# A change to a kernel

A Trainium2 kernel in raw Bass. Each change is traced through the code before it is run; then its result is given, and at the end why.

## The inputs

From the reference program:

~~~python
D_MODEL = 1024
BATCH = 1
SEQ = 1024
DEPTH = 1
MEM_LEN = 256
RW_HEADS = 8
RW_HEAD_DIM = 64
RW_WIDTH = RW_HEADS * RW_HEAD_DIM
DECAY_LORA = 64
AAA_LORA = 64
GATE_LORA = 128
RW_COLS = 3 * RW_WIDTH + DECAY_LORA + AAA_LORA + GATE_LORA
GN_EPS = 64e-5
ML_HEADS = 4
ML_HEAD_DIM = 128
ML_WIDTH = ML_HEADS * ML_HEAD_DIM
ML_CONV = 4
ML_CHUNK = 64
ML_COLS = 4 * ML_WIDTH + 2 * ML_HEADS
ML_NORM_EPS = 1e-6
IN_COLS = RW_COLS + ML_COLS + 2 * D_MODEL
D_FF = 2816
FFN_HALF = 0.5
XA_HEADS = 4
XA_HEAD_DIM = D_MODEL // XA_HEADS
NORM_EPS = 1e-5
kernel_name = "hybrid_rwkv7_mlstm_macaron_memxattn"
~~~

The reference program's inputs, by name, type and shape:

~~~text
x: float32 [1, 1024, 1024]
mem: float32 [1, 256, 1024]
ffn1_norm: float32 [1, 1024]
ffn1_w_gate: float32 [1, 1024, 2816]
ffn1_w_up: float32 [1, 1024, 2816]
ffn1_w_down: float32 [1, 2816, 1024]
mix_norm: float32 [1, 1024]
w_in: float32 [1, 1024, 5896]
rw_mu: float32 [1, 1792]
rw_w0: float32 [1, 512]
rw_w2: float32 [1, 64, 512]
rw_a0: float32 [1, 512]
rw_a2: float32 [1, 64, 512]
rw_g2: float32 [1, 128, 512]
rw_k_k: float32 [1, 512]
rw_k_a: float32 [1, 512]
rw_r_k: float32 [1, 8, 64]
rw_gn_w: float32 [1, 512]
rw_gn_b: float32 [1, 512]
ml_conv_w: float32 [1, 4, 1024]
ml_conv_b: float32 [1, 1024]
ml_i_b: float32 [1, 4]
ml_f_b: float32 [1, 4]
ml_norm: float32 [1, 512]
w_up_rw: float32 [1, 512, 1024]
w_up_ml: float32 [1, 512, 1024]
w_out: float32 [1, 1024, 1024]
xa_norm: float32 [1, 1024]
mem_norm: float32 [1, 1024]
xa_wq: float32 [1, 1024, 1024]
xa_wkv: float32 [1, 1024, 2048]
xa_wo: float32 [1, 1024, 1024]
ffn2_norm: float32 [1, 1024]
ffn2_w_gate: float32 [1, 1024, 2816]
ffn2_w_up: float32 [1, 1024, 2816]
ffn2_w_down: float32 [1, 2816, 1024]
final_norm: float32 [1024]
~~~

## The kernel

This version passes the check below. Parts that the changes do not touch are left out, as marked.

~~~python
from contextlib import ExitStack, nullcontext
import numpy as np
import concourse.bass as bass
from concourse import mybir
P = 128
D = 1024
T = 1024
KD = D // P
HALF = 512
NHALF = T // HALF
MEM = 256
FF = 2816
FFC = FF // P
FF_PARTS = (8, 8, 6)
SEG = 128
NSEG = T // SEG
NH = 8
HD = 64
RC = 4
MH = 4
XH = 4
RW_UNITS = 14
ML_UNITS = 16
LEVELS = 7
DEC = SEG + 1
# ... lines 26 to 29 left out
ML_SCALE = P ** -0.5
# ... lines 31 to 53 left out
class Steps:
    def __init__(self, sem, names):
        self.sem, self.names, self.n = sem, names, len(names)
        self.where = {name: k + 1 for k, name in enumerate(names)}
        self.next = 0
        assert len(self.where) == self.n
    def sig(self, name):
        assert self.names[self.next % self.n] == name, (name, self.names[self.next % self.n])
        self.next += 1
        return self.sem, 1
    def at(self, name, it):
        return self.sem, (it + 1) * self.n + self.where[name]
L_PE, L_ACT, L_POOL = ["lora"], ["th", "ad", "tw", "ta", "gt"], ["kkr", "sq"]
N_PE, N_ACT, N_DVE = ["ss"], ["lnn", "rinv"], ["ssc", "n1", "n2", "rin", "kk"]
SETS = ("a", "b")
MASKED = 4
LATE = {5: ["Mu"], 6: ["Mv"]}
# ... lines 71 to 79 stand in the diff
F_POOL = ["rk", "rkb", "kap", "rho"] + [f"am{n}{x}" for n in range(1, MASKED + 1) for x in SETS]
B_PE = ["U", "Y", "dS", "mean", "var"]
B_ACT = ["Un", "Y0", "Y1", "lnv", "rsv"]
B_DVE = ["dS", "S", "yc", "ve", "g1", "g2", "g3", "y1"]
# ... lines 84 to 91 stand in the diff
ROWS_SEQ, ROWS_ACT, FINAL_SEQ = 15, 3, 53
def layer_kernel(nc, a, out):
    ctx = ExitStack()
# ... lines 95 to 111 left out
    def place(group, after, name, shape, dt=F32):
        at = top.get(group, top[after] if after else base)
# ... lines 114 to 137 left out
    def inside(first, byte, name, shape, dt=F32):
        at = top[first] + byte
# ... lines 140 to 168 left out
    zs, loraw, lora, gsig = mix("zs", block(RW_UNITS)), mix("loraw", (P, 2, RC * P)), mix("lora", (P, SEG)), mix("gsig", (P, SEG))
    dec, cum = mix("dec", (P, RC, DEC)), mix("cum", (P, RC, DEC))
# ... lines 171 to 173 left out
    rho, gout, bv, btok, ktok, vtok, W1m = (mix(n) for n in ("rho", "gout", "bv", "btok", "ktok", "vtok", "W1m"))
    Uf, Mv, Mu = (mix(n, block(NH)) for n in ("Uf", "Mv", "Mu"))
    Zm, Un = mix("Zm", (P, NH, HD)), mix("Un", (P, NH, HD))
    St, S0s = mix("St", (P, RC, HD)), mix("S0s", (P, RC, HD))
    hend, pend = mix("hend", (P, RC, 1)), mix("pend", (P, RC, 1))
    Ys, ysq, yve, yrs, bvb = (mix(n) for n in ("Ys", "ysq", "yve", "yrs", "bvb"))
    ynw = ysq
    assert top["mix"] <= top["common"]
    Pp, Pi = mix("Pp", (P, RC, DEC)), mix("Pi", (P, RC, DEC))
# ... lines 183 to 185 left out
    Am, Bm = mix("Am", block(NH)), mix("Bm", block(NH))
    Ar, Ur, Tr, Wr, Qr = (mix(n, block(NH), F32R) for n in ("Ar", "Ur", "Tr", "Wr", "Qr"))
    AL = mix("AL", (P, 2, NH, SEG), F32R)
    zm = mix("zm", block(ML_UNITS))
    ab, tk = mix("ab", (P, 2, MH, SEG)), mix("tk", (P, 2, MH))
    Eb, Db, Pb, qe, kw, mktok, hm = (mix(n) for n in ("Eb", "Db", "Pb", "qe", "kw", "mktok", "hm"))
    nmt, aden, mve, mrs, mnw = (mix(n, (P, MH)) for n in ("nmt", "aden", "mve", "mrs", "mnw"))
    mst, mmv = mix("mst", (P, MH, 6)), mix("mmv", (P, MH, 2))
    mvx, CN = (mix(n, (P, MH, SEG + 1)) for n in ("mvx", "CN"))
# ... lines 195 to 218 left out
    G = [nc.alloc_psum_tensor(f"G{n}", [P, NHALF, HALF], F32) for n in range(4)]
    def flat(ap):
        return ap.rearrange("p a b -> p (a b)")
# ... lines 222 to 225 left out
    def vbc(name, width):
        return vec[:, VCOL[name]:VCOL[name] + RC].unsqueeze(2).to_broadcast([P, RC, width])
# ... lines 228 to 273 left out
    l_pe, l_act, l_pool = (Steps(sem(n), x) for n, x in (("l_pe", L_PE), ("l_act", L_ACT), ("l_pool", L_POOL)))
    f_pe, f_act, f_dve, f_pool = (Steps(sem(n), x) for n, x in (
        ("f_pe", F_PE), ("f_act", F_ACT), ("f_dve", F_DVE), ("f_pool", F_POOL)))
    b_pe, b_act, b_dve, b_pool = (Steps(sem(n), x) for n, x in (
        ("b_pe", B_PE), ("b_act", B_ACT), ("b_dve", B_DVE), ("b_pool", B_POOL)))
    m_pe, m_act, m_dve, m_pool = (Steps(sem(n), x) for n, x in (
# ... lines 280 to 283 left out
    zs_in, zm_in, rows_out, rows_in = sem("zs_in"), sem("zm_in"), sem("rows_out"), sem("rows_in")
# ... lines 285 to 291 left out
    for f in (1, 2):
# ... lines 293 to 296 left out
        first = 0
# ... lines 298 to 303 left out
        for names, n, tiles, first in stream:
# ... lines 305 to 325 left out
    def pipelined(eng, iteration, ahead=None):
# ... lines 327 to 337 left out
    def pairs_of(g):
        return g[:, :, 0:2 * (SEG + 1)].rearrange("p b (h v) -> p b h v", h=2)
    def bank_act(n):
        return G[n % 2]
    def bank_dve(n):
        return G[2 + n % 2]
    @block.sync
    def _(sp):
        def segment(ap, i):
# ... lines 347 to 353 stand in the diff
                cols = bass.ds(i * SEG, SEG)
                sp.dma_start(ab[:], rows_d[0:2, :, cols].unsqueeze(0).to_broadcast([P, 2, MH, SEG])).then_inc(rows_in, 16)
                sp.dma_start(tk[:], rows_d[2:4, :, cols].rearrange("k h t -> t k h"),
                             allow_slow_non_contiguous=True).then_inc(rows_in, 16)
                sp.wait_ge(*m_dve.at("y1", i - 1))
                sp.dma_start(zm[:], segment(zml_d, i)).then_inc(zm_in, 16)
        def mixers_io():
            sp.wait_ge(phase_end, 3 * MIX_FREE)
            for k, row in enumerate((arow, erow, grow, mrow)):
                sp.dma_start(rows_d[k], row[:]).then_inc(rows_out, 16)
            sp.wait_ge(rows_out, 4 * 16)
            sp.dma_start(uraw[:, 0, :], a["up"][0]).then_inc(raw_in[u0 % 2], 16)
            pipelined(sp, iteration)
            sp.wait_ge(*f_pe.at("gate", LAST))
        for names, n, tiles, first, u0 in runs():
            w, m = tiles * P, len(names)
            def load(k, name, idx, u):
                sp.wait_ge(split_made, u + (credit - 1))
                sp.dma_start(raw[:, k, 0:w], a[name][idx]).then_inc(raw_in[k], 16)
# ... lines 373 to 384 left out
    def _(pool):
# ... lines 386 to 389 left out
        tt = nc.gpsimd.tensor_tensor
# ... lines 391 to 397 left out
        def ahead(i):
            pool.wait_ge(zs_in, i * 16 + 16)
            tt(kk[:], zs[:, 4:8, :], vbc("rw_k_k", SEG), ALU.mult).then_inc(*l_pool.sig("kkr"))
            pool.wait_ge(*l_pool.at("kkr", i))
            tt(ksq[:], kk[:], kk[:], ALU.mult).then_inc(*l_pool.sig("sq"))
        def iteration(i, front, back, more=True):
            F, B, M = f_pool, b_pool, m_pool
            j = i - 1
            up = next(u for names, n, tiles, first, u in runs() if names == ["up"])
            def output():
                pool.wait_ge(*b_dve.at("y1", j))
                tt(Ys[:], Ys[:], vbc("rw_gn_w", SEG), ALU.mult).then_inc(*B.sig("y2"))
                pool.wait_ge(*B.at("y2", j))
                tt(Ys[:], Ys[:], bvb[:], ALU.add).then_inc(*B.sig("y3"))
                pool.wait_ge(*B.at("y3", j))
                tt(yres[:, RC:KD, bass.ds(j * SEG, SEG)], Ys[:], gout[:], ALU.mult).then_inc(*B.sig("y4"))
            if back:
                tt(bvb[:], bv[:], vbc("rw_gn_b", SEG), ALU.add).then_inc(*B.sig("bvb"))
            if front:
                pool.wait_ge(rows_in, i * 32 + 32)
                tt(ab[:, 0], ab[:, 0], copies(C_ADD, MH), ALU.add).then_inc(*M.sig("arg"))
                pool.wait_ge(*f_dve.at("kmod", i))
                tt(rkb[:], zs[:, 0:4, :], kmod[:], ALU.mult).then_inc(*F.sig("rk"))
                pool.wait_ge(*F.at("rk", i))
                tt(rkb[:], rkb[:], vbc("rw_r_k", SEG), ALU.mult).then_inc(*F.sig("rkb"))
                pool.wait_ge(*f_act.at("Pi", i))
                tt(kap[:], kmod[:], Pi[:, :, 1:DEC], ALU.mult).then_inc(*F.sig("kap"))
                pool.wait_ge(*b_pe.at("Y", j))
                tt(rho[:], zs[:, 0:4, :], Pp[:, :, 1:DEC], ALU.mult).then_inc(*F.sig("rho"))
            if not front:
                split_unit(up + 1, raw[:, (up + 1) % 2, :], whi[:, (up + 1) % 2, :], wlo[:, (up + 1) % 2, :])
            if back:
                pool.wait_ge(*b_dve.at("yc", j))
                tt(ysq[:], Ys[:], Ys[:], ALU.mult).then_inc(*B.sig("ysq"))
# ... lines 432 to 441 stand in the diff
                        pool.wait_ge(*f_dve.at(f"A{x}", i))
                    else:
                        pool.wait_ge(*f_pe.at(f"A0{x}" if n == 2 else f"W{n - 2}{x}", i))
# ... lines 445 to 454 stand in the diff
                split_unit(up, uraw[:, 0, :], uhi[:, 0, :], ulo[:, 0, :])
        nc.gpsimd.memset(zero[:], 0.0).then_inc(zero_made, 1)
        pool.wait_ge(zero_made, 1)
        for names, n, tiles, first, u0 in runs():
            w, total = tiles * P, n * len(names)
            def split(k, u, turn, behind=2, hi=None, lo=None):
# ... lines 461 to 464 left out
                nc.gpsimd.tensor_tensor(hi, raw[:, k, 0:w], zero[:].to_broadcast([P, w]),
                                        ALU.add).then_inc(hi_made, 1)
# ... lines 467 to 492 left out
    def _(pe):
# ... lines 494 to 580 left out
        def first(i):
            ahead(i)
            key_norms(i)
        def ahead(i):
            pe.wait_ge(*f_dve.at("Q", i - 1))
            pe.wait_ge(*l_act.at("ad", i))
            for r in range(RC):
                nc.tensor.matmul(G[1][:, 0, r * P:(r + 1) * P], loraw[0:HD, 0, r * P:(r + 1) * P], lora[0:HD, :],
                                 start=True, stop=True)
                last = nc.tensor.matmul(G[1][:, 1, r * P:(r + 1) * P], loraw[HD:P, 0, r * P:(r + 1) * P],
                                        lora[HD:P, :], start=True, stop=True)
            last.then_inc(*l_pe.sig("lora"))
        def iteration(i, front, back, more=True):
            F, B, M = f_pe, b_pe, m_pe
            j = i - 1
            g0, g1, g2, m0, m1 = G[0], G[1], G[2], G[3][:, 0, :], G[3][:, 1, :]
            heads = [(e * RC + r, e, r, slice(e * HD, (e + 1) * HD)) for r in range(RC) for e in range(2)]
# ... lines 598 to 601 left out
            def gram(left, right, dst):
                for n, e, r, rows in heads:
                    last = nc.tensor.matmul(dst[:, e, r * P:(r + 1) * P], left[rows, r, :], right[rows, r, :],
                                            start=True, stop=True)
                return last
            def eight(dst, left, right):
                for n in range(NH):
                    last = nc.tensor.matmul(flat(dst[:])[:, n * P:(n + 1) * P], left[:, n, :], right[:, n, :],
                                            start=True, stop=True)
                return last
            def pair(h):
                return G[3][:, h // 2, h % 2 * (SEG + 1):(h % 2 + 1) * (SEG + 1)]
            def stay_awake(bank, n):
                for _ in range(n):
                    nc.tensor.matmul(bank, idr[:, 0:P], idr[:], start=True, stop=True)
            if front:
# ... lines 618 to 630 stand in the diff
                    nc.tensor.matmul(g2[rows, e, r * P:(r + 1) * P], vtok[:, r, rows], Mv[:, n, :], start=r == 0,
                                     stop=False, skip_group_check=True)
                for n, e, r, rows in heads:
                    nc.tensor.matmul(g2[rows, e, r * P:(r + 1) * P], S0s[rows, r, :], rho[rows, r, :], start=False,
                                     stop=False, skip_group_check=True)
                if front:
                    pe.wait_ge(*l_act.at("ta", i))
                for n, e, r, rows in heads:
                    nc.tensor.matmul(g1[rows, 1, r * HD:(r + 1) * HD], ktok[:, r, rows], vtok[:, r, rows],
                                     start=r == 0, stop=False, skip_group_check=True)
                pe.wait_ge(*b_act.at("Un", j))
                for n, e, r, rows in heads:
                    last = nc.tensor.matmul(g2[rows, e, r * P:(r + 1) * P], Un[:, n, :], Mu[:, n, :], start=False,
                                            stop=r == RC - 1, skip_group_check=True)
                last.then_inc(*B.sig("Y"))
# ... lines 646 to 648 left out
                last.then_inc(*B.sig("dS"))
            if front:
                pe.wait_ge(*l_act.at("ta", i))
# ... lines 652 to 654 left out
                pe.wait_ge(zm_in, i * 16 + 16)
                pe.wait_ge(*m_dve.at("y1", i - 1))
                pe.wait_ge(*b_act.at("Un", j))
                turn(m0, zm[:, MH:2 * MH, :]).then_inc(*M.sig("kT"))
                turn(m1, zm[:, 2 * MH:3 * MH, :]).then_inc(*M.sig("vT"))
                pe.wait_ge(*f_act.at("Zc", i - 1))
                pe.wait_ge(*f_dve.at("alpha", i))
                turn(g0[:, 0, :], alpha).then_inc(*F.sig("aT"))
                pe.wait_ge(*b_dve.at("dS", j))
                pe.wait_ge(*f_dve.at("Q", i - 1))
                turn(g1[:, 1, :], zs[:, 8:12, :]).then_inc(*F.sig("vT"))
                pe.wait_ge(*f_dve.at("bv", i))
                turn(g0[:, 1, :], beta).then_inc(*F.sig("bT"))
                pe.wait_ge(*f_pool.at("kap", i))
                turn(g1[:, 0, :], kap).then_inc(*F.sig("kT"))
            if back:
                pe.wait_ge(*b_act.at("Y1", j))
                nc.tensor.matmul(g2[:, 0, :], con(C_HONES), flat(Ys[:]), start=True, stop=True).then_inc(*B.sig("mean"))
# ... lines 673 to 693 stand in the diff
                four(g1, e, AL[:, 0], lambda n: idr[:, 0:P]).then_inc(*F.sig(f"A0{x}"))
            def mlstm(n):
                if n == 1:
                    pe.wait_ge(*m_act.at("vtok", i))
                    pe.wait_ge(*m_dve.at("qe", i))
                    for h in range(MH):
# ... lines 700 to 719 stand in the diff
                        pe.wait_ge(*n_dve.at("ssc", i + 1))
                    pe.wait_ge(*f_pool.at("rho", i))
                    gram(beta, rho, G[3]).then_inc(*F.sig("Mu"))
# ... lines 723 to 730 stand in the diff
                    if n <= MASKED:
                        pe.wait_ge(*f_pool.at(f"am{n}{x}", i))
# ... lines 733 to 739 stand in the diff
                    stay_awake(g0[:, 1, :], 2)
                pe.wait_ge(*f_act.at(f"Tc{n}a", i))
                four(g0, 0, Tr, lambda n: Wr[:, n, :]).then_inc(*F.sig(f"E{n}a"))
# ... lines 743 to 751 stand in the diff
            pe.wait_ge(*f_dve.at("Mv", i))
            gram(kap, alpha, G[3]).then_inc(*F.sig("B"))
            if not back:
                stay_awake(g0[:, 0, :], 4)
            pe.wait_ge(*f_act.at("Tc", i))
            pe.wait_ge(*f_dve.at("Q", i))
# ... lines 758 to 763 stand in the diff
                                        start=True, stop=True)
            last.then_inc(*F.sig("Wst"))
            for n, e, r, rows in heads:
# ... lines 767 to 776 stand in the diff
            def half(bank, k, n, ready=None, wh=whi, wl=wlo):
                part = slice(n * RC, (n + 1) * RC)
                return product(bank, k, range(n * RC, (n + 1) * RC), yhi[:, part, :], ylo[:, part, :], ready, wh, wl)
            k = (c.unit + 1) % 2
            assert bank_dve(c.dve) is G[3]
# ... lines 782 to 784 left out
            pe.wait_ge(*b_act.at("Un", LAST))
# ... lines 786 to 788 left out
            pe.wait_ge(*b_dve.at("dS", LAST))
            half(bank_act(c.act + 1), k, 1)
            pe.wait_ge(*b_dve.at("ve", LAST))
# ... lines 792 to 806 left out
        def gates_and_memory(first, n, part):
            with loop(pe, n) as i:
                for r in range(2):
                    gate, kv, s = c.unit + 2 * r, c.unit + 2 * r + 1, (c.unit + r) % 2
# ... lines 811 to 820 left out
                    else:
# ... lines 822 to 825 left out
                        for m in range(2):
                            rows, dst = slice(m * P, (m + 1) * P), bank[:, m, 0:MEM]
# ... lines 828 to 835 left out
        def attend(i, front, back, more=True):
            g0, g1, g2, g3 = G
# ... lines 838 to 893 left out
    def _(act):
# ... lines 895 to 1019 left out
        def ahead_gate(i):
            activation(gsig[:], zs[:, 13, :], ACT.Tanh, scale=0.5).then_inc(*l_act.sig("gt"))
        def key_roots(i):
            act.wait_ge(*n_dve.at("ssc", i))
            activation(flat(rinv[:]), flat(ssc[:]), ACT.Ln, scale=2.0 ** 20).then_inc(*n_act.sig("lnn"))
            act.wait_ge(*n_act.at("lnn", i))
            activation(flat(rinv[:]), flat(rinv[:]), ACT.Exp, scale=-0.5,
# ... lines 1027 to 1041 stand in the diff
                                  bias=hw0[:, r:r + 1])
            last.then_inc(*l_act.sig("tw"))
            for r in range(RC):
                last = activation(ga[:, r, :], G[1][:, 1, r * P:(r + 1) * P], ACT.Tanh, scale=0.5,
                                  bias=hw0[:, RC + r:RC + r + 1])
            last.then_inc(*l_act.sig("ta"))
            if gate:
                ahead_gate(i)
        def iteration(i, front, back, more=True):
            F, B, M = f_act, b_act, m_act
            j = i - 1
            g0, g1, g2, m0, m1 = G[0], G[1], G[2], G[3][:, 0, :], G[3][:, 1, :]
            if front:
                act.wait_ge(rows_in, i * 32 + 32)
                act.wait_ge(*m_dve.at("C", i - 1))
                activation(Eb[:], ab[:, 1], ACT.Exp).then_inc(*M.sig("E"))
                activation(nmt[:], tk[:, 1, :], ACT.Exp, scale=-1.0).then_inc(*M.sig("nm"))
                act.wait_ge(*f_dve.at("cc", i))
                activation(flat(Pp[:]), flat(dec[:]), ACT.Exp, scale=-KAPPA).then_inc(*F.sig("P"))
                activation(flat(Pi[:]), flat(dec[:]), ACT.Exp, scale=KAPPA).then_inc(*F.sig("Pi"))
            if not front:
                act.wait_ge(*m_dve.at("y1", LAST))
                split_output(0)
                split_output(1)
            if back:
                act.wait_ge(*b_pe.at("U", j))
                activation(Un[:].rearrange("p (e r) v -> p e (r v)", e=2), G[3][:, :, 0:RC * HD], ACT.Copy,
                           scale=-1.0).then_inc(*B.sig("Un"))
# ... lines 1070 to 1074 left out
                for e in range(2):
                    rows = slice(e * HD, (e + 1) * HD)
                    activation(flat(Ys[rows]), g2[rows, e, :], ACT.Copy).then_inc(*B.sig(f"Y{e}"))
            if front:
                for name, dst, src in (("a", atok, g0[:, 0, :]), ("v", vtok, g1[:, 1, :]), ("b", btok, g0[:, 1, :]),
                                       ("k", ktok, g1[:, 0, :])):
                    act.wait_ge(*f_pe.at(f"{name}T", i))
                    if name == "v":
                        act.wait_ge(*b_pe.at("dS", j))
                    activation(flat(dst[:]), src, ACT.Copy).then_inc(*F.sig(f"{name}tok"))
                act.wait_ge(*m_pe.at("kT", i))
                activation(flat(mktok[:]), m0, ACT.Copy).then_inc(*M.sig("ktok"))
                act.wait_ge(*m_pe.at("vT", i))
                activation(mvx[:, :, 0:SEG], m1.rearrange("p (h v) -> p h v", h=MH), ACT.Copy).then_inc(*M.sig("vtok"))
                act.wait_ge(*m_pool.at("arg", i))
                for h in range(MH):
                    last = activation(Db[:, h, :], ab[:, 0, h, :], ACT.Exp, bias=tk[:, 0, h:h + 1])
                last.then_inc(*M.sig("D"))
                if back:
                    log_exp_tables()
            def output_root():
                act.wait_ge(*b_dve.at("ve", j))
                activation(flat(yrs[:]), flat(yve[:]), ACT.Ln).then_inc(*B.sig("lnv"))
                act.wait_ge(*B.at("lnv", j))
                activation(flat(yrs[:]), flat(yrs[:]), ACT.Exp, scale=-0.5).then_inc(*B.sig("rsv"))
            if not front:
                output_root()
                first_gates()
                return
            def half(ap, e):
                return ap[:, e * RC:(e + 1) * RC, :].rearrange("p n t -> p (n t)")
# ... lines 1106 to 1113 stand in the diff
                    activation(half(Wr, e), g1[:, e, :], ACT.Copy).then_inc(*F.sig(f"Wc{n}{x}"))
# ... lines 1115 to 1120 stand in the diff
                if n == 3:
                    act.wait_ge(*m_dve.at("ve", i))
                    activation(mrs[:], mve[:], ACT.Ln).then_inc(*M.sig("lnv"))
                    act.wait_ge(*M.at("lnv", i))
# ... lines 1125 to 1143 stand in the diff
            act.wait_ge(dve_seq, ROWS_SEQ + 1)
            activation(arow[:], grow[:], ACT.Abs).then_inc(act_seq, 1)
            act.wait_ge(act_seq, c.seq + 1)
# ... lines 1147 to 1150 left out
        def split_output(n):
            activation(yhi[:, (n + RC) % KD, :], yres[:, n, :], ACT.Copy).then_inc(*sp_act.sig(f"c{n % 2}"))
# ... lines 1153 to 1159 left out
        def merge():
# ... lines 1161 to 1163 left out
            def chunks(i, more):
                for r in range(2):
                    act.wait_ge(*mg_dve.at(f"mo{r}", i))
                    activation(hhi[:, i * 2 + r, :], mo[:, r, :], ACT.Copy).then_inc(*mg_act.sig(f"h{r}"))
# ... lines 1168 to 1176 left out
        def attend(i, front, back, more=True):
            g0, g1, g2, g3 = G
# ... lines 1179 to 1240 left out
    def _(dve):
# ... lines 1242 to 1246 left out
        tt, ts, stt = nc.vector.tensor_tensor, nc.vector.tensor_scalar, nc.vector.scalar_tensor_tensor
# ... lines 1248 to 1394 left out
        def newton(S, names, r, v, w, i):
            stt(flat(w[:]), flat(r[:]), -0.5, flat(r[:]), ALU.mult, ALU.mult).then_inc(*S.sig(names[0]))
            dve.wait_ge(*S.at(names[0], i))
            tt(flat(w[:]), flat(w[:]), flat(v[:]), ALU.mult).then_inc(*S.sig(names[1]))
            dve.wait_ge(*S.at(names[1], i))
            stt(flat(r[:]), flat(w[:]), 1.5, flat(r[:]), ALU.add, ALU.mult).then_inc(*S.sig(names[2]))
            dve.wait_ge(*S.at(names[2], i))
# ... lines 1402 to 1404 left out
        def key_root(i, k):
            N, r, w = n_dve, flat(rinv[:]), flat(nw[:])
            if k == 0:
                dve.wait_ge(*n_act.at("rinv", i))
                stt(w, r, -0.5, r, ALU.mult, ALU.mult).then_inc(*N.sig("n1"))
            elif k == 1:
                dve.wait_ge(*N.at("n1", i))
                tt(w, w, flat(ssc[:]), ALU.mult).then_inc(*N.sig("n2"))
            else:
                dve.wait_ge(*N.at("n2", i))
                stt(r, w, 1.5, r, ALU.add, ALU.mult).then_inc(*N.sig("rin"))
                dve.wait_ge(*N.at("rin", i))
                tt(kk[:], kk[:], rinv[:], ALU.mult).then_inc(*N.sig("kk"))
        def first_keys(i):
            key_sums(i)
            for k in range(3):
                key_root(i, k)
        def iteration(i, front, back, more=True):
            F, B, M = f_dve, b_dve, m_dve
            j = i - 1
            g0, g1, g2, m0, m1 = G[0], G[1], G[2], G[3][:, 0, :], G[3][:, 1, :]
            def copies(col, n=NH):
                return con(col).unsqueeze(1).to_broadcast([P, n, P])
            def three(ap):
                return ap.rearrange("p (n t) -> p n t", t=SEG)
            def gram(name, dst, src, mask):
                nc.vector.copy_predicated(dst[:], copies(mask).bitcast(U32), three(flat(src[:]))).then_inc(*F.sig(name))
# ... lines 1432 to 1441 stand in the diff
                dve.wait_ge(*F.at("dec", i))
                nc.vector.tensor_tensor_scan(flat(cum[:]), con(C_RST, RC * DEC), flat(dec[:]), 0.0, ALU.mult,
                                             ALU.add).then_inc(*F.sig("scan"))
# ... lines 1445 to 1447 left out
                tt(dec[:], cum[:], hend[:].to_broadcast([P, RC, DEC]), ALU.subtract).then_inc(*F.sig("cc"))
                dve.wait_ge(*l_act.at("gt", i))
                ts(gsig[:], gsig[:], 0.5, 0.5, ALU.mult, ALU.add).then_inc(*F.sig("gs"))
                dve.wait_ge(*l_act.at("ta", i))
                ts(ga[:], ga[:], 0.5, 0.5, ALU.mult, ALU.add).then_inc(*F.sig("av"))
                dve.wait_ge(*F.at("av", i))
                stt(gu[:], ga[:], -1.0, vbc("rw_k_a", SEG), ALU.add, ALU.mult).then_inc(*F.sig("gu"))
# ... lines 1455 to 1460 stand in the diff
                tt(alpha[:], kk[:], Pp[:, :, 0:SEG], ALU.mult).then_inc(*F.sig("alpha"))
                dve.wait_ge(*F.at("kka", i))
                tt(beta[:], kka[:], Pi[:, :, 1:DEC], ALU.mult).then_inc(*F.sig("beta"))
            if not front:
                for n in range(RC):
                    split_output(n)
            if back:
                dve.wait_ge(*b_pe.at("dS", j))
                tt(St[:], S0s[:], g1[:, 1, 0:RC * HD].rearrange("p (r v) -> p r v", r=RC), ALU.add).then_inc(*B.sig("dS"))
                dve.wait_ge(*B.at("dS", j))
                tt(St[:], St[:], pend[:].to_broadcast([P, RC, HD]), ALU.mult).then_inc(*B.sig("S"))
            if front:
# ... lines 1473 to 1488 stand in the diff
                dve.wait_ge(*f_pe.at(f"A0{SETS[e]}", i))
                tt(Ur[:, four(e), :], copies(C_ID, RC), three(g1[:, e, :]), ALU.subtract).then_inc(*F.sig(f"U0{SETS[e]}"))
            def update(n, e):
                done = F.sig(f"U{n}{SETS[e]}")
                dve.wait_ge(*f_pe.at(f"E{n}{SETS[e]}", i))
                if n <= MASKED:
                    tt(Ur[:, four(e), :], Ur[:, four(e), :].bitcast(F32), three(g0[:, e, :]), ALU.subtract).then_inc(*done)
                    return
                b = 1 << n
                for top in range(0, P, 2 * b):
                    block = ts(Ur[top:top + b, four(e), top + b:top + 2 * b], three(g0[top:top + b, e, :])[:, :, top + b:top + 2 * b],
                               -1.0, None, ALU.mult)
                block.then_inc(*done)
            for e, x in enumerate(SETS):
# ... lines 1503 to 1521 stand in the diff
                    nc.vector.reciprocal(aden[:], aden[:]).then_inc(*M.sig("rec"))
                    dve.wait_ge(*M.at("rec", i))
                    tt(hm[:].rearrange("p (b h) v -> p b h v", b=2), pairs_of(G[3])[:, :, :, 0:SEG],
# ... lines 1525 to 1533 stand in the diff
                        last = nc.vector.bn_aggr(mmv[:, h, :], mst[:, h, :])
                    last.then_inc(*M.sig("mv"))
# ... lines 1536 to 1545 stand in the diff
                    tt(mnw[:], mnw[:], mve[:], ALU.mult).then_inc(*M.sig("g2"))
                    dve.wait_ge(*M.at("g2", i))
                    stt(mrs[:], mnw[:], 1.5, mrs[:], ALU.add, ALU.mult).then_inc(*M.sig("g3"))
                    dve.wait_ge(*M.at("g3", i))
                    for h in range(MH):
                        last = ts(hm[:, h, :], hm[:, h, :], mmv[:, h, 0:1], mrs[:, h:h + 1], ALU.subtract, ALU.mult)
                    last.then_inc(*M.sig("yn"))
                if n == 4:
                    if more:
                        key_sums(i + 1)
# ... lines 1556 to 1563 stand in the diff
                    gram("Mv", Mv, G[3], C_UPEQ)
            if more:
# ... lines 1566 to 1581 stand in the diff
            step(ts(grow[:], grow[:], gbias[:, 1:2], None, ALU.add))
            step(ts(ifr[:], ifr[:], gbias[:, 0:1], None, ALU.add))
            step(ts(brow[:], grow[:], 0.0, None, ALU.min))
            dve.wait_ge(act_seq, ROWS_ACT + 3)
            step(tt(brow[:], brow[:], nrow[:], ALU.subtract))
            step(nc.vector.tensor_tensor_scan(mrow[:], brow[:], ifr[:], 0.0, ALU.add, ALU.max))
        def mlstm_rows():
            for n in range(NSEG):
                cols = slice(n * SEG, (n + 1) * SEG)
                step(nc.vector.tensor_tensor_scan(arow[:, cols], con(C_ONES, P, MH), brow[:, cols], 0.0, ALU.mult,
                                                  ALU.add))
# ... lines 1593 to 1603 left out
        def merge():
            S = mg_dve
# ... lines 1606 to 1622 left out
        def attend(i, front, back, more=True):
# ... lines 1624 to 1722 left out
        at = 0
# ... lines 1724 to 1761 left out
~~~

## The check

Each version is built for the chip and then run in the instruction-level simulator with its race detector on. The run must end, and the outputs must be finite and agree with the reference within bounds. A version can fail by a data race, a semaphore race, a deadlock, NaN or inf, wrong values, a read of memory that it has not written, or a refusal by the build. The simulator fills memory that was never written with NaN and refuses most reads of bytes that still belong to an earlier tile.

## Change 1, to the kernel above

~~~diff
--- before.py
+++ after.py
@@ -71,9 +71,9 @@
 F_PE = (["bonus", "aT", "vT", "bT", "kT", "A"] + [f"A0{x}" for x in SETS]
         + [y for n in range(1, LEVELS) for y in [f"W{n}a", f"V{n}a", f"W{n}b", f"V{n}b", f"E{n}a"] + LATE.get(n, [])
            + [f"E{n}b"]]
-        + ["F", "V", "B", "UQ", "Wst", "Z", "gate"])
+        + ["F", "V", "B", "UQ", "gate", "Wst", "Z"])
 F_ACT = (["P", "Pi", "atok", "vtok", "btok", "ktok"] + [f"Ar{x}" for x in SETS]
-         + [f"{y}{n}{x}" for n in range(1, LEVELS) for x in SETS for y in ("Wc", "Tc")] + ["Tc", "W1c", "Zc", "gev"])
+         + [f"{y}{n}{x}" for n in range(1, LEVELS) for x in SETS for y in ("Wc", "Tc")] + ["Tc", "W1c", "gev", "Zc"])
 F_DVE = (["dec", "scan", "hend", "cc", "gs", "av", "gu", "kmod", "kka",
           "alpha", "beta", "bv", "pend"] + [y for x in SETS for y in (f"am0{x}", f"A{x}")] + ["U0a", "U0b"]
          + [y for n in range(1, LEVELS) for y in [f"U{n}a", f"U{n}b"] + LATE.get(n, [])] + ["Q", "S0s", "B", "Uf"])
@@ -84,8 +84,8 @@
 B_POOL = ["bvb", "ysq", "y2", "y3", "y4"]
 M_PE = ["kT", "vT", "S", "num", "dC", "yT"]
 M_ACT = ["E", "nm", "ktok", "vtok", "D", "aden", "lnv", "rsv"]
-M_DVE = ["P", "qe", "dmax", "rec", "hm", "st", "mv", "ve", "C", "g1", "g2", "g3", "yn", "y1"]
-M_POOL = ["arg", "kw", "zg", "dec"]
+M_DVE = ["qe", "P", "dmax", "rec", "hm", "st", "C", "mv", "ve", "g1", "g2", "g3", "yn", "y1"]
+M_POOL = ["arg", "kw", "dec", "zg"]
 XQ_ACT = ["q"]
 XP_PE, XP_ACT, XP_DVE = ["S"], ["e"], ["mx", "nmx", "r", "p"]
 XO_PE, XO_ACT, XO_DVE = ["T", "O"], ["pt0", "pt1", "hi"], ["lo"]
@@ -347,7 +347,8 @@
             return ap.rearrange("u p t -> p u t")[:, :, bass.ds(i * SEG, SEG)]
         def iteration(i, front, back):
             if front:
-                sp.wait_ge(*f_dve.at("Ab", i - 1))
+                sp.wait_ge(*f_dve.at("bv", i - 1))
+                sp.wait_ge(*f_act.at("vtok", i - 1))
                 sp.wait_ge(*f_pool.at("rho", i - 1))
                 sp.dma_start(zs[:], segment(zrw_d, i)).then_inc(zs_in, 16)
                 sp.wait_ge(*m_act.at("D", i - 1))
@@ -432,10 +433,6 @@
             if not front:
                 output()
                 return
-            pool.wait_ge(*m_act.at("D", i))
-            tt(kw[:], mktok[:], Db[:, :, SEG - 1:SEG].to_broadcast([P, MH, SEG]), ALU.mult).then_inc(*M.sig("kw"))
-            pool.wait_ge(zm_in, i * 16 + 16)
-            tt(zm[:, 12:16, :], zm[:, 12:16, :], vbc("ml_norm", SEG), ALU.mult).then_inc(*M.sig("zg"))
             for n in range(1, MASKED + 1):
                 for e, x in enumerate(SETS):
                     if n == 1:
@@ -445,10 +442,17 @@
                     part = slice(e * RC, (e + 1) * RC)
                     tt(AL[:, n % 2, part, :], Am[:, part, :], copies(C_LEV + n * P, RC),
                        ALU.mult).then_inc(*F.sig(f"am{n}{x}"))
-            pool.wait_ge(*m_pe.at("num", i))
-            tt(CN[:], CN[:], Eb[:, :, SEG - 1:SEG].to_broadcast([P, MH, SEG + 1]), ALU.mult).then_inc(*M.sig("dec"))
-            if more:
-                ahead(i + 1)
+                if n == 1:
+                    pool.wait_ge(*m_act.at("D", i))
+                    tt(kw[:], mktok[:], Db[:, :, SEG - 1:SEG].to_broadcast([P, MH, SEG]), ALU.mult).then_inc(*M.sig("kw"))
+                if n == 2 and more:
+                    ahead(i + 1)
+                if n == 3:
+                    pool.wait_ge(*m_pe.at("num", i))
+                    tt(CN[:], CN[:], Eb[:, :, SEG - 1:SEG].to_broadcast([P, MH, SEG + 1]),
+                       ALU.mult).then_inc(*M.sig("dec"))
+            pool.wait_ge(zm_in, i * 16 + 16)
+            tt(zm[:, 12:16, :], zm[:, 12:16, :], vbc("ml_norm", SEG), ALU.mult).then_inc(*M.sig("zg"))
             if back:
                 output()
             if not more:
@@ -618,13 +622,14 @@
                 if not back:
                     stay_awake(g0[:, 1, :], 6)
             if back:
+                pe.wait_ge(*f_act.at("W1c", j))
+                for n, e, r, rows in heads:
+                    nc.tensor.matmul(G[3][:, e, r * HD:(r + 1) * HD], W1m[rows, r, :], S0s[rows, r, :],
+                                     start=r == 0, stop=False, skip_group_check=True)
                 pe.wait_ge(*f_act.at("Zc", j))
                 for n, e, r, rows in heads:
-                    nc.tensor.matmul(G[3][:, e, r * HD:(r + 1) * HD], Uf[:, n, :], Zm[:, n, :], start=r == 0, stop=False,
-                                     skip_group_check=True)
-                for n, e, r, rows in heads:
-                    last = nc.tensor.matmul(G[3][:, e, r * HD:(r + 1) * HD], W1m[rows, r, :], S0s[rows, r, :],
-                                            start=False, stop=r == RC - 1, skip_group_check=True)
+                    last = nc.tensor.matmul(G[3][:, e, r * HD:(r + 1) * HD], Uf[:, n, :], Zm[:, n, :], start=False,
+                                            stop=r == RC - 1, skip_group_check=True)
                 last.then_inc(*B.sig("U"))
                 pe.wait_ge(*f_act.at("gev", j))
                 for n, e, r, rows in heads:
@@ -673,21 +678,24 @@
             if front:
                 pe.wait_ge(*f_act.at("ktok", i))
                 gram(alpha, beta, g1).then_inc(*F.sig("A"))
+            if front:
+                pe.wait_ge(*m_act.at("ktok", i))
+                for h in range(MH):
+                    last = nc.tensor.matmul(m0[:, h * SEG:(h + 1) * SEG], zm[:, MH + h, :], zm[:, h, :], start=True,
+                                            stop=True)
+                last.then_inc(*M.sig("S"))
             if back:
                 pe.wait_ge(*b_pool.at("ysq", j))
                 nc.tensor.matmul(g2[:, 1, :], con(C_HONES), flat(ysq[:]), start=True, stop=True).then_inc(*B.sig("var"))
             if not front:
                 return
-            pe.wait_ge(*m_act.at("ktok", i))
-            for h in range(MH):
-                last = nc.tensor.matmul(m0[:, h * SEG:(h + 1) * SEG], zm[:, MH + h, :], zm[:, h, :], start=True, stop=True)
-            last.then_inc(*M.sig("S"))
             def four(dst, e, left, right):
                 for n in range(e * RC, (e + 1) * RC):
                     last = nc.tensor.matmul(dst[:, e, n % RC * P:(n % RC + 1) * P], left[:, n, :], right(n),
                                             start=True, stop=True)
                 return last
-            stay_awake(g2[:, 0, :], 3)
+            if not back:
+                stay_awake(g2[:, 0, :], 3)
             for e, x in enumerate(SETS):
                 pe.wait_ge(*f_dve.at(f"am0{x}", i))
                 pe.wait_ge(*f_dve.at(f"A{x}", i))
@@ -700,20 +708,22 @@
                         nc.tensor.matmul(pair(h), Pb[:, h, :], mvx[:, h, :], start=True, stop=False)
                         last = nc.tensor.matmul(pair(h), qe[:, h, :], CN[:, h, :], start=False, stop=True)
                     last.then_inc(*M.sig("num"))
-                elif n == 3:
+                elif n == 2:
                     pe.wait_ge(*m_pool.at("kw", i))
                     pe.wait_ge(*m_dve.at("hm", i))
                     for h in range(MH):
                         last = nc.tensor.matmul(pair(h), kw[:, h, :], mvx[:, h, :], start=True, stop=True)
                     last.then_inc(*M.sig("dC"))
-                elif n == 4:
+                elif n == 3:
                     pe.wait_ge(*m_dve.at("C", i))
                     if more:
                         key_norms(i + 1)
+                    else:
+                        stay_awake(g0[:, 1, :], 3)
+                elif n == 4:
+                    stay_awake(g0[:, 1, :], 1 if back else 3)
                     pe.wait_ge(*m_dve.at("yn", i))
                     turn(m0, hm).then_inc(*M.sig("yT"))
-                    if not back:
-                        stay_awake(g0[:, 1, :], 2)
                 elif n == 5:
                     pe.wait_ge(*m_dve.at("y1", i))
                     if more:
@@ -723,8 +733,6 @@
                 elif n == 6:
                     pe.wait_ge(*f_dve.at("Mu", i))
                     gram(kap, rho, G[3]).then_inc(*F.sig("Mv"))
-                else:
-                    stay_awake(g0[:, 1, :], 3 if back else 4)
             for n in range(1, LEVELS):
                 for e, x in enumerate(SETS):
                     pe.wait_ge(*f_dve.at(f"U{n - 1}{x}", i))
@@ -733,7 +741,7 @@
                     elif n == MASKED + 1:
                         pe.wait_ge(*f_act.at(f"Ar{x}", i))
                     four(g1, e, AL[:, n % 2] if n <= MASKED else Ar, lambda n: Ur[:, n, :]).then_inc(*F.sig(f"W{n}{x}"))
-                    if n == 1:
+                    if n == 1 and e == 1:
                         pe.wait_ge(*b_dve.at("ve", j))
                     four(g2, e, Ur, lambda n: idr[:, 0:P]).then_inc(*F.sig(f"V{n}{x}"))
                 if not back:
@@ -743,9 +751,10 @@
                 mlstm(n)
                 pe.wait_ge(*f_act.at(f"Tc{n}b", i))
                 four(g0, 1, Tr, lambda n: Wr[:, n, :]).then_inc(*F.sig(f"E{n}b"))
-            for x in SETS:
+            for e, x in enumerate(SETS):
                 pe.wait_ge(*f_dve.at(f"U{LEVELS - 1}{x}", i))
-            eight(g1, Am, Ur[:].bitcast(F32)).then_inc(*F.sig("F"))
+                last = four(g1, e, Am, lambda n: Ur[:, n, :].bitcast(F32))
+            last.then_inc(*F.sig("F"))
             for n in range(NH):
                 last = nc.tensor.matmul(flat(g2[:])[:, n * P:(n + 1) * P], Ur[:, n, :], idr[:, 0:P], start=True, stop=True)
             last.then_inc(*F.sig("V"))
@@ -758,6 +767,10 @@
             eight(g0, Tr, Qr).then_inc(*F.sig("UQ"))
             if more:
                 ahead(i + 1)
+            for r in range(RC):
+                last = nc.tensor.matmul(g2[:, 0, r * P:(r + 1) * P], loraw[:, 1, r * P:(r + 1) * P], gsig[:],
+                                        start=True, stop=True)
+            last.then_inc(*F.sig("gate"))
             pe.wait_ge(*f_dve.at("Uf", i))
             for n, e, r, rows in heads:
                 last = nc.tensor.matmul(g2[rows, 1, r * P:(r + 1) * P], atok[:, r, rows], Uf[:, n, :],
@@ -767,10 +780,6 @@
                 last = nc.tensor.matmul(g0[:, 0, n * HD:(n + 1) * HD], Bm[:, n, :], vtok[:, r, rows],
                                         start=True, stop=True)
             last.then_inc(*F.sig("Z"))
-            for r in range(RC):
-                last = nc.tensor.matmul(g2[:, 0, r * P:(r + 1) * P], loraw[:, 1, r * P:(r + 1) * P], gsig[:],
-                                        start=True, stop=True)
-            last.then_inc(*F.sig("gate"))
         def merge():
             def output_chunk(t):
                 pe.wait_ge(*sp_dve.at(f"l{t % 2}", 2 + t // 2))
@@ -1027,15 +1036,17 @@
                        bias=cst[:, C_RSC:C_RSC + 1]).then_inc(*n_act.sig("rinv"))
         def tanh_exp_tables():
             nc.scalar.preload_act_table_set("exp_and_others")
+        def lora_in(i):
+            act.wait_ge(zs_in, i * 16 + 16)
+            activation(lora[0:HD, :], zs[0:HD, 12, :], ACT.Tanh).then_inc(*l_act.sig("th"))
+            activation(lora[HD:P, :], zs[HD:P, 12, :], ACT.Copy).then_inc(*l_act.sig("ad"))
         def first(i):
             tanh_exp_tables()
+            lora_in(i)
             ahead(i)
             log_exp_tables()
             key_roots(i)
         def ahead(i, gate=True):
-            act.wait_ge(zs_in, i * 16 + 16)
-            activation(lora[0:HD, :], zs[0:HD, 12, :], ACT.Tanh).then_inc(*l_act.sig("th"))
-            activation(lora[HD:P, :], zs[HD:P, 12, :], ACT.Copy).then_inc(*l_act.sig("ad"))
             act.wait_ge(*l_pe.at("lora", i))
             for r in range(RC):
                 last = activation(dec[:, r, 1:DEC], G[1][:, 0, r * P:(r + 1) * P], ACT.Tanh, scale=0.5,
@@ -1106,8 +1117,6 @@
             for e, x in enumerate(SETS):
                 act.wait_ge(*f_dve.at(f"A{x}", i))
                 activation(half(Ar, e), half(Am, e), ACT.Copy).then_inc(*F.sig(f"Ar{x}"))
-            if back:
-                output_root()
             for n in range(1, LEVELS):
                 for e, x in enumerate(SETS):
                     act.wait_ge(*f_pe.at(f"W{n}{x}", i))
@@ -1115,6 +1124,8 @@
                     act.wait_ge(*f_pe.at(f"V{n}{x}", i))
                     activation(half(Tr, e), g2[:, e, :], ACT.Copy).then_inc(*F.sig(f"Tc{n}{x}"))
                 if n == 1:
+                    if back:
+                        output_root()
                     act.wait_ge(*m_pe.at("num", i))
                     activation(aden[:].rearrange("p (b h) -> p b h", b=2), pairs_of(G[3])[:, :, :, SEG], ACT.Abs).then_inc(
                         *M.sig("aden"))
@@ -1125,19 +1136,20 @@
                     activation(mrs[:], mrs[:], ACT.Exp, scale=-0.5).then_inc(*M.sig("rsv"))
                 if n == 5 and more:
                     key_roots(i + 1)
+            if more:
+                tanh_exp_tables()
+                lora_in(i + 1)
             act.wait_ge(*f_pe.at("V", i))
             activation(flat(Tr[:]), flat(g2[:]), ACT.Copy).then_inc(*F.sig("Tc"))
             if more:
-                tanh_exp_tables()
                 ahead(i + 1, gate=False)
             act.wait_ge(*f_pe.at("Wst", i))
             activation(flat(W1m[:]), g2[:, 1, :], ACT.Copy).then_inc(*F.sig("W1c"))
-            act.wait_ge(*f_pe.at("Z", i))
-            activation(flat(Zm[:]), g0[:, 0, :], ACT.Copy).then_inc(*F.sig("Zc"))
-            act.wait_ge(*f_pe.at("gate", i))
             if back:
                 act.wait_ge(*b_pool.at("y4", j))
             activation(flat(gout[:]), g2[:, 0, :], ACT.Copy).then_inc(*F.sig("gev"))
+            act.wait_ge(*f_pe.at("Z", i))
+            activation(flat(Zm[:]), g0[:, 0, :], ACT.Copy).then_inc(*F.sig("Zc"))
             if more:
                 ahead_gate(i + 1)
         def mlstm_rows():
@@ -1432,10 +1444,20 @@
             def output_variance():
                 dve.wait_ge(*b_pe.at("var", j))
                 ts(flat(yve[:]), g2[:, 1, :], 1.0 / HD, GN_EPS, ALU.mult, ALU.add).then_inc(*B.sig("ve"))
-            def output_norm():
-                dve.wait_ge(*b_act.at("rsv", j))
-                newton(B, ("g1", "g2", "g3"), yrs, yve, ynw, j)
-                tt(Ys[:], Ys[:], yrs[:], ALU.mult).then_inc(*B.sig("y1"))
+            def output_norm(k):
+                r, w, v = flat(yrs[:]), flat(ynw[:]), flat(yve[:])
+                if k == 0:
+                    dve.wait_ge(*b_act.at("rsv", j))
+                    stt(w, r, -0.5, r, ALU.mult, ALU.mult).then_inc(*B.sig("g1"))
+                elif k == 1:
+                    dve.wait_ge(*B.at("g1", j))
+                    tt(w, w, v, ALU.mult).then_inc(*B.sig("g2"))
+                elif k == 2:
+                    dve.wait_ge(*B.at("g2", j))
+                    stt(r, w, 1.5, r, ALU.add, ALU.mult).then_inc(*B.sig("g3"))
+                else:
+                    dve.wait_ge(*B.at("g3", j))
+                    tt(flat(Ys[:]), flat(Ys[:]), r, ALU.mult).then_inc(*B.sig("y1"))
             if front:
                 dve.wait_ge(*l_act.at("tw", i))
                 ts(dec[:, :, 1:DEC], dec[:, :, 1:DEC], 1.0, None, ALU.add).then_inc(*F.sig("dec"))
@@ -1455,6 +1477,8 @@
                 dve.wait_ge(*F.at("gu", i))
                 stt(flat(kmod[:]), flat(gu[:]), 1.0, zs[:, 4:8, :].rearrange("p r t -> p (r t)"), ALU.add,
                     ALU.mult).then_inc(*F.sig("kmod"))
+                if back:
+                    key_root(i, 2)
                 dve.wait_ge(*n_dve.at("kk", i))
                 tt(kka[:], kk[:], ga[:], ALU.mult).then_inc(*F.sig("kka"))
                 dve.wait_ge(*f_act.at("Pi", i))
@@ -1473,16 +1497,21 @@
                 dve.wait_ge(*f_pe.at("bonus", i))
                 dve.wait_ge(*b_pool.at("bvb", j))
                 tt(bv[:], three(g0[:, 1, :]), zs[:, 8:12, :], ALU.mult).then_inc(*F.sig("bv"))
+                dve.wait_ge(*m_act.at("E", i))
+                dve.wait_ge(zm_in, i * 16 + 16)
+                stt(flat(qe[:]), zm[:, 0:MH, :].rearrange("p h t -> p (h t)"), ML_SCALE, flat(Eb[:]), ALU.mult,
+                    ALU.mult).then_inc(*M.sig("qe"))
             if back:
                 dve.wait_ge(*b_pe.at("mean", j))
                 stt(flat(Ys[:]), g2[:, 0, :], -1.0 / HD, flat(Ys[:]), ALU.mult, ALU.add).then_inc(*B.sig("yc"))
             if not front:
                 output_variance()
-                output_norm()
+                for k in range(4):
+                    output_norm(k)
                 return
-            dve.wait_ge(*f_pe.at("A", i))
             tt(pend[:], Pp[:, :, DEC - 1:DEC], con(C_ONES, 1).unsqueeze(1).to_broadcast([P, RC, 1]),
                ALU.mult).then_inc(*F.sig("pend"))
+            dve.wait_ge(*f_pe.at("A", i))
             def four(e):
                 return slice(e * RC, (e + 1) * RC)
             def first(e):
@@ -1503,19 +1532,28 @@
                 tt(AL[:, 0, four(e), :], three(g1[:, e, :]), copies(C_LEV, RC), ALU.mult).then_inc(*F.sig(f"am0{x}"))
                 nc.vector.copy_predicated(Am[:, four(e), :], copies(C_LOW, RC).bitcast(U32),
                                           three(g1[:, e, :])).then_inc(*F.sig(f"A{x}"))
+            first(0)
+            first(1)
             if back:
                 output_variance()
-            first(0)
-            first(1)
             dve.wait_ge(*m_act.at("D", i))
             dve.wait_ge(*m_pe.at("S", i))
             stt(flat(Pb[:]), m0, ML_SCALE, flat(Db[:]), ALU.mult, ALU.mult).then_inc(*M.sig("P"))
-            stt(flat(qe[:]), zm[:, 0:MH, :].rearrange("p h t -> p (h t)"), ML_SCALE, flat(Eb[:]), ALU.mult,
-                ALU.mult).then_inc(*M.sig("qe"))
             for n in range(1, LEVELS):
+                if n == 6 and back:
+                    output_norm(2)
                 update(n, 0)
+                if n == 2:
+                    for h in range(2):
+                        nc.vector.bn_stats(mst[:, h, :], hm[:, h, :])
+                if n == 3 and back:
+                    output_norm(0)
+                if n == 5 and back:
+                    output_norm(1)
+                if n == 6 and back:
+                    output_norm(3)
                 update(n, 1)
-                if n == 2:
+                if n == 1:
                     dve.wait_ge(*m_act.at("aden", i))
                     tt(aden[:], aden[:], nmt[:], ALU.max).then_inc(*M.sig("dmax"))
                     dve.wait_ge(*M.at("dmax", i))
@@ -1525,9 +1563,14 @@
                        aden[:].rearrange("p (b h) -> p b h", b=2).unsqueeze(3).to_broadcast([P, 2, 2, SEG]),
                        ALU.mult).then_inc(*M.sig("hm"))
                     dve.wait_ge(*M.at("hm", i))
-                    for h in range(MH):
+                if n == 2:
+                    for h in range(2, MH):
                         last = nc.vector.bn_stats(mst[:, h, :], hm[:, h, :])
                     last.then_inc(*M.sig("st"))
+                    dve.wait_ge(*m_pool.at("dec", i))
+                    dve.wait_ge(*m_pe.at("dC", i))
+                    CN4 = CN[:].rearrange("p (b h) v -> p b h v", b=2)
+                    tt(CN4, CN4, pairs_of(G[3]), ALU.add).then_inc(*M.sig("C"))
                     dve.wait_ge(*M.at("st", i))
                     nc.vector.memset(mve[:], 0.0)
                     for h in range(MH):
@@ -1536,10 +1579,6 @@
                     dve.wait_ge(*M.at("mv", i))
                     ts(mve[:], mmv[:, :, 1], ML_EPS, None, ALU.add).then_inc(*M.sig("ve"))
                 if n == 3:
-                    dve.wait_ge(*m_pool.at("dec", i))
-                    dve.wait_ge(*m_pe.at("dC", i))
-                    CN4 = CN[:].rearrange("p (b h) v -> p b h v", b=2)
-                    tt(CN4, CN4, pairs_of(G[3]), ALU.add).then_inc(*M.sig("C"))
                     dve.wait_ge(*m_act.at("rsv", i))
                     stt(mnw[:], mrs[:], -0.5, mrs[:], ALU.mult, ALU.mult).then_inc(*M.sig("g1"))
                     dve.wait_ge(*M.at("g1", i))
@@ -1556,8 +1595,6 @@
                     dve.wait_ge(*m_pe.at("yT", i))
                     dve.wait_ge(*m_pool.at("zg", i))
                     tt(yres[:, 0:RC, bass.ds(i * SEG, SEG)], three(m0), zm[:, 12:16, :], ALU.mult).then_inc(*M.sig("y1"))
-                    if back:
-                        output_norm()
                 if n == 5:
                     gram("Mu", Mu, G[3], C_UPEQ)
                 if n == 6:
@@ -1566,16 +1603,16 @@
                 key_root(i + 1, 0)
             dve.wait_ge(*f_pe.at("F", i))
             tt(Qr[:], copies(C_ID), three(flat(g1[:])), ALU.subtract).then_inc(*F.sig("Q"))
+            dve.wait_ge(*b_dve.at("S", j))
+            tt(S0s[:], St[:], Pi[:, :, 0:1].to_broadcast([P, RC, HD]), ALU.mult).then_inc(*F.sig("S0s"))
+            dve.wait_ge(*f_pe.at("B", i))
             if more:
                 key_root(i + 1, 1)
-            dve.wait_ge(*b_dve.at("S", j))
-            dve.wait_ge(*f_pe.at("B", i))
-            tt(S0s[:], St[:], Pi[:, :, 0:1].to_broadcast([P, RC, HD]), ALU.mult).then_inc(*F.sig("S0s"))
+            else:
+                nc.vector.memset(mnw[:], 0.0)
             gram("B", Bm, G[3], C_UP)
             dve.wait_ge(*f_pe.at("UQ", i))
             tt(flat(Uf[:]), flat(Ur[:]).bitcast(F32), flat(g0[:]), ALU.add).then_inc(*F.sig("Uf"))
-            if more:
-                key_root(i + 1, 2)
         def mlstm_rows_sums():
             assert c.seq == ROWS_SEQ, c.seq
             dve.wait_ge(x_in, 2 * 16)
~~~

### Trace

1. Hunks in order.
 - F_PE: `gate` moves before `Wst`, `Z`. F_ACT: `gev` moves before `Zc`.
 - M_DVE: `qe` and `P` swap, and `C` moves after `st`. M_POOL: `dec` moves before `zg`.
 - SP: the `zs` load waits on `bv` and `vtok` in place of `Ab`.
 - Pool: `kw`, `ahead(i + 1)` and `dec` go inside the masked loop; `zg` goes after it.
 - PE: W1m·S0s precedes Uf·Zm in G[3]; `S` precedes `var`; `dC` goes to n=2 and key norms to n=3; the `ve` wait is only for e=1; F is split by set; `gate` is earlier.
 - ACT: `lora_in` is split off, `output_root` goes after n=1, and the `gate` wait is dropped.
 - DVE: `output_norm` is in four parts, `key_root(i, 2)` moves to the next trip, `qe` follows `bv`, `pend` precedes the A wait, the mLSTM work is one level earlier, and `S0s` precedes the B wait.

2. Do the DVE increments match M_DVE? Issued: `qe`, `P`, then at n=1 `dmax`, `rec`, `hm`; at n=2 `st`, `C`, `mv`, `ve`; at n=3 `g1`, `g2`, `g3`, `yn`; at n=4 `y1`. The list agrees, so the assert in `sig` is quiet. B_DVE: `ve`, `g1` (n=3), `g2` (n=5), `g3` and `y1` (n=6) agree. Pool issues `arg`, `kw`, `dec`, `zg`, which agrees. PE issues `UQ`, `gate`, `Wst`, `Z`, and ACT issues `W1c`, `gev`, `Zc`; both agree.

3. `zs` refill: are all readers finished? DVE reads `kmod` and `bv`, covered by `bv`. The PE turn of `zs[:, 8:12]` precedes `vtok`. Pool's last read is `rho`. ACT's reads of slices 12 and 13 precede DVE's waits on `gt` and `ta`, which lie before `bv`. The order holds.

4. `kk` overwritten by Pool `ahead(i + 1)` during trip i: it waits `zs_in`, whose load waited `bv` i. DVE issued `kka` and `alpha` before `bv`, and signals count in DVE order. `key_root(i, 2)` runs for i=1..7, and trip 0 is served by `first_keys`. This closes.

5. Cycle check for `C` at n=2. DVE waits Pool `dec`, which follows am3. Am3 waits `W1a` and `W1b`, and `ahead(i + 1)` waits the `zs` load, which needs only early steps of trip i. `dC` waits `kw` and `hm`, and `hm` comes at DVE n=1. PE reaches E2a through Tc2a, which needs only U1. No cycle appears.

6. The moved U product: W1m·S0s starts bank e at r=0 and writes columns r*64. For r=1..3 the bits are clear, so those matmuls overwrite; Uf·Zm then adds with start False. `W1c` j implies `Wst` j, before which PE waited `Uf` j, which is after `B` and `S0s` on DVE. G[3] and S0s are ready.

7. V1a is no longer behind `ve`. It writes g2[:,0], whose last reader is `yc`; PE waited `ysq`, and Pool waited `yc` for that. The variance sits in g2[:,1], a different bank, and V1b still waits `ve`. Closed by `if n == 1 and e == 1:` and the `ysq` wait.

8. The gate evacuation lost its own wait. ACT waits `Wst`, one later than `gate` in F_PE, and the Trainium skill (TensorE: Matmul & The Clock Gate) says matmuls complete in program order. Rewriting `gsig` by `ahead_gate` is behind the same wait.

9. The swap of `qe` and `P`: who waits on either? PE at `mlstm(1)` holds
 `pe.wait_ge(*m_act.at("vtok", i))`
 `pe.wait_ge(*m_dve.at("qe", i))`
 and then runs `nc.tensor.matmul(pair(h), Pb[:, h, :], mvx[:, h, :], start=True, stop=False)`.
 `Pb` is written by DVE `stt(flat(Pb[:]), m0, ...)`, signalled as `P`. With 14 names, `at("qe", 0)` was 14+2=16 and `at("P", 0)` 15, so the old wait covered both. Now `qe` is 15 and `P` is 16. The wait is met at 15, before `P`, and no hunk changes it or adds a wait for `P`.

10. Does any other wait on the way imply `P`? DVE order is `qe`, ..., U0a, U0b, `ve`, wait D, wait S, `P`, update(1,0). Before `mlstm(1)` PE waited U0a and U0b, am1a and am1b, `ve` j and Tc1a. U0b and `ve` are issued before `P`. The am1 steps come from Pool, behind A and the A0 products only. Tc1a comes from ACT behind W1a and V1a, which need U0a; the `Wc` and `Tc` copies wait on PE alone. The first DVE signal after `P` on F is U1a, which needs E1a; PE waits on it only in n=2. The turn is n=1, so nothing printed orders `P` before `num`.

11. Consequences for trip 0 and each later trip: PE reads `Pb` unordered against DVE's write. Also pair(0) and pair(1) write G[3] bank 0, the same m0 that DVE is reading for `P`. That is a same-bank PE write against a DVE read, which the PSUM page gives as a collision. On a favourable schedule the values may be right, since PE has W1, V1 and E1a to do first, but the detector needs an ordering edge and finds none.

12. `S0s` written before the B wait: the PE readers for j precede F i, which DVE waited on for Q. `pend` is rewritten after DVE's wait for `mean`, before which PE waited `bv` i, issued after `S` on DVE. The `mnw` memset comes after `g3` was waited on. These close.

13. SP's `sp.wait_ge(*f_pe.at("gate", LAST))` used to name the last F step. Now `Wst` and `Z` of the last trip, reading `atok`, `Uf`, `Bm` and `vtok`, and DVE's `Uf` reading `Ur`, may still run when the `raw` loads start. Whether `raw`, `whi` or `wlo` shares bytes with these depends on placement lines left out. It is a second possible race, not needed for the verdict.

14. Weighing: the counts and cycles close, so a build refusal or a hang is not indicated. The fault of steps 9 to 11 exists on every schedule as a missing edge and is met in the first mixer trip, ahead of step 13. The forecast is a data race on `Pb` and on G[3] bank 0 between DVE's `P` and PE's `num`.

Verdict before the run: it fails with a data race (chance of passing: 4 in 100).

### Result

The version failed with a data race.

~~~text
RaceCondition: Single-core race (core 0)
READ(Pb_141) without proper synchronization with prior op WRITE(Pb_141) which is DVE instruction #345, but this READ is only synchronized with DVE instructions through #344.
Prior Instruction I-10711 : DVE TensorScalarPtr wait:S[m_pe]>=9 out=[dt.float32@Pb_141_set:[[512, 128], [1, 512]]] in=[dt.float32@G3_set:[[1024, 128], [1, 512]], 0.08838834764831845, dt.float32@Db_140_set:[[512, 128], [1, 512]]] op0=AluOpType.mult reverse0=False op1=AluOpType.mult reverse1=False apply_transpose=False is_tensor_scalar_addr=False is_scalar_tensor_tensor=True is_tensor_tensor_scan=False negate_second_output=False  update:S[m_dve]++1
Current Instruction I-4583 :  PE Matmult wait:S[m_dve]>=15 out=[dt.float32@G3_set:[[1024, 128], [1, 129]]] in=[dt.float32@mvx_153_set:[[516, 128], [1, 129]], dt.float32@Pb_141_set:[[512, 128], [1, 128]]] start_tensor_calc=True stop_tensor_calc=False tile_size=(128, 128) tile_position=(0, 0) 
~~~

## Trying a fix

Step 9 found this fault: the READ is PE's `num` with wait 15, `qe`'s count; the WRITE is DVE #345, `P`, count 16. Waiting for `P` covers both. Step 13's same slip, `gate` no longer last in F_PE, is mended with `Z`.

~~~diff
--- before.py
+++ after.py
@@ -366,5 +366,5 @@
             sp.dma_start(uraw[:, 0, :], a["up"][0]).then_inc(raw_in[u0 % 2], 16)
             pipelined(sp, iteration)
-            sp.wait_ge(*f_pe.at("gate", LAST))
+            sp.wait_ge(*f_pe.at("Z", LAST))
         for names, n, tiles, first, u0 in runs():
             w, m = tiles * P, len(names)
@@ -704,5 +704,5 @@
                 if n == 1:
                     pe.wait_ge(*m_act.at("vtok", i))
-                    pe.wait_ge(*m_dve.at("qe", i))
+                    pe.wait_ge(*m_dve.at("P", i))
                     for h in range(MH):
                         nc.tensor.matmul(pair(h), Pb[:, h, :], mvx[:, h, :], start=True, stop=False)
~~~

In trip 0 the PE wait rises from 15 to 16, so `Pb` is written and bank 0 of G[3] is read before `num`. `P` needs only `D`, `S` and, behind `ve`, `var`, all issued before `mlstm(1)`, so no cycle forms. `Z` at LAST needs nothing from the later loads. No count changes. The remaining risk is a second fault hidden behind the first, likely in left-out lines. Chance of passing: 85 in 100.

The patched version passed the check.

The pass confirms that waiting for `P` cures the race; it was not run on a chip. The wait holds `num` until `P`, which it has to follow in any case because it reads `Pb`.

"`P` needs only `D`, `S`" leaves out `A` and the `A0` products, which DVE awaits first; no cycle follows. Whether the `Z` hunk closes a race rests on left-out placement lines, as step 13 said. No run tested it alone, so it may only hold the loads longer.

## Why change 1 failed

The rule comes from `Steps.at` and DVE's program order: a counting wait covers only the steps up to its own place in the list. Before the change `P` stood ahead of `qe`, so the wait for `qe` also protected the read of `Pb` and the reuse of `m0`.

On a chip the edge is missing too: an early PE takes a stale `Pb`, and the PSUM page makes overlapping accesses to that bank a collision.

The trace in hindsight. The forecast was right. Step 9 decided it, and its counts recount correctly. Step 10 closed the other paths.

Three supporting statements are false. Step 1 says DVE's mLSTM work is one level earlier: only `dmax`, `rec`, `hm` and `C` change level, while `mv` and `ve` stay at n=2, `g1` to `yn` at n=3 and `y1` at n=4. Step 5 says E2a comes "through Tc2a, which needs only U1": `W2a` also waits for `am2a`, and ACT issues `Tc2a` only after `aden`, which waits for `num`. No cycle follows. Step 10 puts am1 "behind A and the A0 products only": for n=1 Pool waits for `A{x}` alone, and the A0 wait belongs to n=2.

The message settles the `Pb` pair. It does not name the G[3] pair of step 11, which follows from the same missing edge in the printed lines.

To carry over. When a change reorders names in a counted semaphore list, recount each wait on that list, also those on names that others moved past, and check that every access that relied on the wait, a read of an operand or a reuse of a bank, is still ordered by it or by another path.
